# A change to a kernel

A Trainium2 kernel in Tile. Each change is traced through the code before it is run; then its result is given, and at the end why.

## The inputs

From the reference program:

~~~python
D_MODEL = 2048
BATCH = 1
SEQ = 256
DEPTH = 1
CHUNK = 64
Q_BLOCK = 128
N_MEM = 256
HG_HEADS = 16
HG_KDIM = 128
HG_VDIM = D_MODEL // HG_HEADS
HG_K = HG_HEADS * HG_KDIM
HG_V = HG_HEADS * HG_VDIM
MLA_HEADS = 16
Q_LORA = 512
KV_LORA = 512
QK_NOPE = 128
QK_ROPE = 64
V_HEAD = 128
MLA_QK = QK_NOPE + QK_ROPE
MLA_V = MLA_HEADS * V_HEAD
ROPE_THETA = 10000.0
XA_HEADS = 4
XA_HEAD_DIM = 128
XA_WIDTH = XA_HEADS * XA_HEAD_DIM
D_FF = 5632
FFN_RESIDUAL_WEIGHT = 0.5
EPS = 1e-6
IN_SPLITS = (HG_K, HG_K, HG_V, HG_V, Q_LORA, KV_LORA, QK_ROPE, D_MODEL, D_MODEL)
IN_DIM = HG_K + HG_K + HG_V + HG_V + Q_LORA + KV_LORA + QK_ROPE + D_MODEL + D_MODEL
kernel_name = 'hybrid_hgrn2_mla_macaron_sandwich_memory_block'
~~~

The reference program's inputs, by name, type and shape:

~~~text
x: float32 [1, 256, 2048]
mem: float32 [1, 256, 2048]
positions: int32 [1, 256]
hgrn_lb_logits: float32 [2, 2048]
ffn1_pre_g: float32 [1, 2048]
ffn1_w_gate: float32 [1, 2048, 5632]
ffn1_w_up: float32 [1, 2048, 5632]
ffn1_w_down: float32 [1, 5632, 2048]
ffn1_post_g: float32 [1, 2048]
mix_pre_g: float32 [1, 2048]
w_in: float32 [1, 2048, 13376]
hg_norm_g: float32 [1, 2048]
mla_q_norm_g: float32 [1, 512]
mla_w_q_up: float32 [1, 512, 3072]
mla_kv_norm_g: float32 [1, 512]
mla_w_kv_up: float32 [1, 512, 4096]
w_branch_a: float32 [1, 2048, 2048]
w_branch_b: float32 [1, 2048, 2048]
w_out: float32 [1, 2048, 2048]
mix_post_g: float32 [1, 2048]
xa_pre_g: float32 [1, 2048]
xa_mem_g: float32 [1, 2048]
xa_w_q: float32 [1, 2048, 512]
xa_w_k: float32 [1, 2048, 512]
xa_w_v: float32 [1, 2048, 512]
xa_w_o: float32 [1, 512, 2048]
xa_post_g: float32 [1, 2048]
ffn2_pre_g: float32 [1, 2048]
ffn2_w_gate: float32 [1, 2048, 5632]
ffn2_w_up: float32 [1, 2048, 5632]
ffn2_w_down: float32 [1, 5632, 2048]
ffn2_post_g: float32 [1, 2048]
~~~

## The kernel

This version passes the check below.

~~~python
import math
from contextlib import ExitStack
import concourse.bass as bass
import concourse.tile as tile
from concourse import mybir
from concourse._compat import with_exitstack
from concourse.masks import make_identity
F32 = mybir.dt.float32
F32R = mybir.dt.float32r
BF16 = mybir.dt.bfloat16
I32 = mybir.dt.int32
U8 = mybir.dt.uint8
AF = mybir.ActivationFunctionType
ALU = mybir.AluOpType
AX = mybir.AxisListType
P = 128
D = 2048
T = 256
KC = D // P
DFF = 5632
EPS = 1e-6
NBLK = DFF // 256
SEG = ((0, 12), (12, 22))
NEG = -1.0e30
SKEW = 2
HOLD = 1
TAIL = 5
WARM = 12
GCOL = {"ffn1": 0, "mix": 16, "xa": 32, "mem": 48, "ffn2": 64, "qn": 80, "kvn": 84, "hg": 88, "lb0": 104, "lb1": 120}
NGC = 136
GROW = {"ffn1": 0, "mix": 1, "xa": 2, "ffn2": 3}
class Layer:
    def __init__(self, ctx, tc, A):
        self.tc, self.nc, self.A = tc, tc.nc, A
        nc = self.nc
        ep = lambda name, bufs, **k: ctx.enter_context(tc.tile_pool(name=name, bufs=bufs, **k))
        self.cst = ep("cst", 1)
        self.small = ep("small", 4)
        self.wraw = ep("wraw", 4)
        self.wsp = ep("wsp", 3)
        self.xp = ep("xp", 4)
        self.hp = ep("hp", 4)
        self.sl = ep("sl", 1)
        self.t2 = ep("t2", 6)
        self.jk = ep("jk", 1)
        self.gb = ep("gb", 2)
        self.pg = ep("pg", 4, space=bass.MemoryType.PSUM)
        self.pm = ep("pm", 4, space=bass.MemoryType.PSUM)
        self.n = 0
        self.plan, self.at, self.ready = [], 0, 0
        self.spare = {}
        self.last_mm = None
        self.q = []
        self.pending = []
        self.later = []
        self.ident = self.cst.tile([P, P], F32, name="ident")
        make_identity(nc, self.ident)
        self.gc = self.cst.tile([P, NGC], F32, name="gc")
        nc.gpsimd.dma_start(out=self.gc, in_=A["gcol"])
    def nm(self, s):
        self.n += 1
        return f"{s}_{self.n}"
    SLOTS = {"A": 8, "B": 6, "G": 4, "C": 5}
    def slot(self, tag, s="s", dt=F32):
        return self.sl.tile([P, 1024], dt, name=self.nm(s), tag=tag, bufs=self.SLOTS[tag])
    def tmp(self, s="t", dt=F32):
        return self.t2.tile([P, 512], dt, name=self.nm(s), tag="t")
    def sm(self, n, s="m"):
        return self.small.tile([P, n], F32, name=self.nm(s), tag=f"sm{n}", bufs=8)
    def bank(self, s="pm"):
        return self.pm.tile([P, 512], F32, name=self.nm(s), tag="m")
    def feed(self, ahead):
        nc = self.nc
        while self.ready < min(self.at + ahead, len(self.plan)):
            src = self.plan[self.ready]
            spare = self.ready in self.spare
            n = src.shape[-1]
            raw = self.wraw.tile([P, n], F32, name=self.nm("raw"), tag="raw")
            nc.sync.dma_start(out=raw, in_=src)
            if spare:
                hi, lo = self.slot(self.spare[self.ready], "whi", F32R), self.slot(self.spare[self.ready], "wlo", F32R)
            else:
                hi = self.wsp.tile([P, n], F32R, name=self.nm("whi"), tag="whi")
                lo = self.wsp.tile([P, n], F32R, name=self.nm("wlo"), tag="wlo")
            self.last_hi = nc.scalar.activation(hi, raw, AF.Copy)
            nc.vector.tensor_tensor(lo, raw, hi.bitcast(F32), ALU.subtract)
            self.q.append((hi, lo))
            self.ready += 1
    def weights(self, behind=False):
        with self.tc.high_priority(), self.tc.issue_after(self.last_lo.ins) if behind else ExitStack():
            self.feed(1)
        self.at += 1
        return self.q.pop(0)
    def gemm(self, act, k0, k1, name="g", head=0, tail=0, warm=0):
        nc = self.nc
        ps = [self.pg.tile([P, 512], F32, name=self.nm(name), tag="g") for _ in range(2)]
        if warm:
            self.keep_warm(ps[1], warm)
        n = (k1 - k0) // 2
        groups = ([range(head)] if head else []) + [range(i, i + 1) for i in range(head, n - tail)] + ([range(n - tail, n)] if tail else [])
        for grp in groups:
            if grp[0] >= head and (grp[0] - head) % 2 == 0:
                self.settle(1)
            w = [self.weights(self.pending and grp[0] > head) for _ in grp]
            if self.later and self.later[0][0] <= self.at:
                with self.tc.issue_after(self.last_hi.ins):
                    self.later.pop(0)[1]()
            ks = [k0 + 2 * t + c for t in grp for c in range(2)]
            order = [(k, m) for k in ks for m in range(2)] if len(ks) == 2 else [(k, m) for m in range(2) for k in ks]
            for k, m in order:
                wh, wl = w[(k - ks[0]) // 2]
                c = slice(512 * ((k - k0) % 2), 512 * ((k - k0) % 2) + 512)
                ah, al = act(k, m)
                nc.tensor.matmul(ps[m], lhsT=ah, rhs=wh[:, c], start=(k == k0), stop=False)
                nc.tensor.matmul(ps[m], lhsT=ah, rhs=wl[:, c], start=False, stop=False)
                self.last_mm = nc.tensor.matmul(ps[m], lhsT=al, rhs=wh[:, c], start=False, stop=(k == k1 - 1))
        self.settle()
        return ps
    def keep_warm(self, ps, n):
        with self.tc.issue_after(self.last_mm.ins) if self.last_mm else ExitStack():
            for _ in range(n):
                self.nc.tensor.matmul(ps[:, :P], lhsT=self.ident, rhs=self.ident, start=True, stop=True)
    def rstd(self, ss, n, width):
        v = self.nc.vector
        a, y, t = self.sm(n, "ra"), self.sm(n, "ry"), self.sm(n, "rt")
        v.tensor_scalar(a, ss, 1.0 / width, EPS, ALU.mult, ALU.add)
        v.tensor_scalar(y.bitcast(I32), a.bitcast(I32), -0.5, 1597463007.0, ALU.mult, ALU.add)
        v.tensor_scalar(a, a, -0.5, None, ALU.mult)
        for i in range(3):
            if n == 1:
                v.scalar_tensor_tensor(t, y, a, y, ALU.mult, ALU.mult)
            else:
                v.tensor_tensor(t, y, y, ALU.mult)
                v.tensor_tensor(t, t, a, ALU.mult)
            v.scalar_tensor_tensor(y, t, 1.5, y, ALU.add, ALU.mult)
        return y
    def rstd_tile(self, ss, m, width):
        s = self.sm(1, "s1")
        self.nc.vector.tensor_reduce(s, ss[:, 4 * m : 4 * m + 4], axis=AX.X, op=ALU.add)
        return self.rstd(s, 1, width)
    def part_split(self, hi, lo, ps, scale=None):
        nc = self.nc
        if scale is not None:
            nc.scalar.activation(hi, ps, AF.Copy, scale=scale)
            nc.vector.scalar_tensor_tensor(lo, ps, scale, hi.bitcast(F32), ALU.mult, ALU.subtract)
        else:
            nc.scalar.activation(hi, ps, AF.Copy)
            nc.vector.tensor_tensor(lo, ps, hi.bitcast(F32), ALU.subtract)
    def gain_split(self, hi, lo, pieces):
        nc = self.nc
        for o, ps, g in pieces:
            ins = nc.scalar.activation(hi[:, o], ps, AF.Identity, scale=self.gc[:, g : g + 1])
        for o, ps, g in pieces:
            self.last_lo = nc.vector.scalar_tensor_tensor(lo[:, o], ps, self.gc[:, g : g + 1], hi[:, o].bitcast(F32), ALU.mult, ALU.subtract)
        return ins
    def turn(self, h, hi, lo):
        nc = self.nc
        b, o = self.tmp("hb"), self.tmp("hT")
        nc.vector.transpose(b, h)
        bv = b.rearrange("p (m c q t) -> p m c q t", m=2, c=2, q=4)
        ov = o.rearrange("p (c m x t) -> p m c x t", c=2, m=2, x=4)
        def strips(x):
            for q in range(4):
                nc.scalar.activation(ov[32 * q : 32 * q + 32, :, :, x, :], bv[32 * x : 32 * x + 32, :, :, q, :], AF.Copy)
        self.defer([lambda x=x: strips(x) for x in range(4)] + [lambda: self.part_split(hi, lo, o)])
    def defer(self, jobs):
        self.later += [(self.at + 3, f) for f in jobs]
    def turn_heads(self, ps, r, func, name, swap):
        nc = self.nc
        o = self.slot("A", name)
        ov = o.rearrange("p (c m x t) -> p m c x t", c=4, m=2, x=4)
        def strips(b, m, x):
            bv = b.rearrange("p (c q t) -> p c q t", c=4, q=4)
            for q in range(4):
                nc.scalar.activation(ov[32 * q : 32 * q + 32, m, :, x, :], bv[32 * x : 32 * x + 32, :, q, :], AF.Copy)
        for m in range(2):
            a, b = self.tmp("ta"), self.tmp("tb")
            nc.scalar.activation(a, ps[m], func, scale=r[m])
            nc.vector.transpose(b, a)
            self.defer([lambda b=b, m=(1 - m if swap else m), x=x: strips(b, m, x) for x in range(4)])
        return o
    def block_T(self, hi, lo, x, gcols=None, scale=None):
        for half in range(2):
            ps = self.bank("pT")
            for c in range(2):
                for m in range(2):
                    self.nc.tensor.transpose(
                        ps[:, c * 256 + m * P : c * 256 + m * P + P],
                        x[:, m * 512 + (2 * half + c) * P : m * 512 + (2 * half + c + 1) * P],
                        self.ident,
                    )
            if gcols is None:
                s = slice(512 * half, 512 * half + 512)
                self.part_split(hi[:, s], lo[:, s], ps, scale=scale)
            else:
                k = 2 * half
                ins = self.gain_split(hi, lo, [(slice(256 * (k + c), 256 * (k + c) + 256), ps[:, 256 * c : 256 * c + 256], gcols + k + c) for c in range(2)])
        return ins if gcols is not None else None
    def sumsq(self, ss_col, src, scale=1.0):
        junk = self.jk.tile([P, 512], BF16, name=self.nm("sq"), tag="jk")
        self.nc.scalar.activation(junk[:, : src.shape[-1]], src, AF.Square, scale=scale, accum_out=ss_col)
    def step(self, xs, which, ys=None, post=None):
        nc = self.nc
        hi = [self.hp.tile([P, 1024], F32R, name=self.nm("hh"), tag="hh") for _ in range(4)]
        lo = [self.hp.tile([P, 1024], F32R, name=self.nm("hl"), tag="hl") for _ in range(4)]
        ss = self.sm(8, "ss")
        def add(j, m, a, b):
            if ys is not None:
                v = slice(m * 512 + a, m * 512 + b)
                nc.vector.scalar_tensor_tensor(xs[j][:, v], ys[j][:, v], post[m][0], xs[j][:, v], ALU.mult, ALU.add)
        g0 = GCOL[which]
        for m in range(2):
            for half in range(2):
                add(0, m, 256 * half, 256 * half + 256)
                ps = self.bank("pT")
                for c in range(2):
                    a = m * 512 + (2 * half + c) * P
                    nc.tensor.transpose(ps[:, c * P : c * P + P], xs[0][:, a : a + P], self.ident)
                self.gain_split(hi[0], lo[0], [(slice((2 * half + c) * 256 + m * P, (2 * half + c) * 256 + m * P + P), ps[:, c * P : c * P + P], g0 + 2 * half + c) for c in range(2)])
        first, r, after, los = self.last_lo, [], [], {}
        def block(j):
            with self.tc.issue_after((los[1] if j == 3 else first).ins):
                for m in range(2):
                    if j == 3 and post is not None:
                        post[m][1]()
                    add(j, m, 0, 512)
                last = self.block_T(hi[j], lo[j], xs[j], gcols=g0 + 4 * j)
                los[j] = self.last_lo
                if j == HOLD:
                    after.append(last)
        def factors():
            with self.tc.issue_after(after[0].ins):
                for j in range(4):
                    for m in range(2):
                        self.sumsq(ss[:, m * 4 + j : m * 4 + j + 1], xs[j][:, m * 512 : m * 512 + 512])
            r.extend(self.rstd_tile(ss, m, D) for m in range(2))
        self.pending = [lambda j=j: block(j) for j in range(1, 4)] + [factors]
        return hi, lo, r
    def settle(self, n=4):
        for f in self.pending[:n]:
            f()
        self.pending = self.pending[n:]
    def load_gain(self, which, j):
        g = self.gb.tile([P, 512], F32, name=self.nm("gb"), tag="gb")
        self.nc.gpsimd.dma_start(out=g, in_=self.A["grow"][GROW[which] : GROW[which] + 1, 512 * j : 512 * j + 512].to_broadcast([P, 512]))
        return g
    def postnorm_block(self, j, m, g, y, src, ss, weight):
        self.sumsq(ss[:, m * 4 + j : m * 4 + j + 1], src)
        gain = lambda: self.nc.vector.scalar_tensor_tensor(y, src, weight, g, ALU.mult, ALU.mult)
        if j < 3:
            return gain()
        return self.rstd_tile(ss, m, D), gain
    def ffn(self, st, which, aside=None):
        nc = self.nc
        act, r = self.halves(st[0], st[1]), st[2]
        ys = [None] * 4
        ss, ry = self.sm(8, "ssy"), []
        for si, (b0, b1) in enumerate(SEG):
            quads = []
            for b in range(b0, b1):
                ps = self.gemm(act, 0, KC, "gu", head=SKEW if b == 0 else 0, warm=WARM if b == 0 else 0)
                if (b - b0) % 2 == 0:
                    tag = "A" if len(quads) < 4 else "B"
                    hi, lo = self.slot(tag, "fh", F32R), self.slot(tag, "fl", F32R)
                    quads.append((hi, lo))
                if b == 0 and aside:
                    with self.tc.issue_after(self.last_lo.ins):
                        aside()
                h = self.tmp("h")
                for m in range(2):
                    sg = self.tmp("sg")
                    nc.scalar.activation(sg[:, :256], ps[m][:, :256], AF.Silu, scale=r[m])
                    nc.vector.scalar_tensor_tensor(h[:, m * 256 : m * 256 + 256], ps[m][:, 256:], r[m], sg[:, :256], ALU.mult, ALU.mult)
                s = slice(512 * ((b - b0) % 2), 512 * ((b - b0) % 2) + 512)
                self.turn(h, hi[:, s], lo[:, s])
            fa = self.halves([q[0] for q in quads], [q[1] for q in quads])
            for j in range(4):
                ps = self.gemm(fa, 0, 2 * (b1 - b0), "dn", tail=TAIL if si == 1 and j == 3 else 0)
                if si == 0:
                    ys[j] = self.slot("G", "y")
                    for m in range(2):
                        nc.scalar.activation(ys[j][:, m * 512 : m * 512 + 512], ps[m], AF.Copy)
                else:
                    g = self.load_gain(which, j)
                    for m in range(2):
                        yv = ys[j][:, m * 512 : m * 512 + 512]
                        nc.vector.tensor_tensor(yv, ps[m], yv, ALU.add)
                        ry.append(self.postnorm_block(j, m, g, yv, yv, ss, 0.5))
        return ys, ry[-2:]
    def plan_ffn(self, which):
        gu, dn = self.A[which + "_gu"], self.A[which + "_dn"]
        for b0, b1 in SEG:
            self.plan += [gu[b, t] for b in range(b0, b1) for t in range(KC // 2)]
            self.plan += [dn[j, t] for j in range(4) for t in range(b0, b1)]
        n = len(self.plan)
        self.spare.update({n - 1 - i: "C" if i < 2 else "B" for i in range(4)})
    def load_x(self):
        xs = []
        for j in range(4):
            x = self.xp.tile([P, 1024], F32, name=self.nm("x"), tag="x")
            for m in range(2):
                with self.tc.high_priority():
                    self.nc.sync.dma_start(out=x[:, m * 512 : m * 512 + 512], in_=self.A["x"][m * P : m * P + P, 512 * j : 512 * j + 512])
            xs.append(x)
            with self.tc.high_priority():
                self.feed(2 * j + 2)
        return xs
    def finish(self, xs, ys, post, out):
        for m in range(2):
            for j in range(4):
                if j == 3:
                    post[m][1]()
                s = slice(m * 512, m * 512 + 512)
                self.nc.vector.scalar_tensor_tensor(ys[j][:, s], ys[j][:, s], post[m][0], xs[j][:, s], ALU.mult, ALU.add)
                eng = self.nc.sync if j % 2 == 0 else self.nc.scalar
                eng.dma_start(out=out[m * P : m * P + P, 512 * j : 512 * j + 512], in_=ys[j][:, s])
    def gemm_T(self, act, nk, name="gt"):
        nc = self.nc
        ps = [self.pg.tile([P, 512], F32, name=self.nm(name), tag="g") for _ in range(2)]
        for k in range(nk):
            if k % 2 == 0:
                wh, wl = self.weights()
            ah, al = act(k)
            for f in range(4):
                c = slice(512 * (k % 2) + f * P, 512 * (k % 2) + f * P + P)
                o = ps[f // 2][:, (f % 2) * 256 : (f % 2) * 256 + 256]
                first, last = k == 0 and f % 2 == 0, k == nk - 1 and f % 2 == 1
                nc.tensor.matmul(o, lhsT=wh[:, c], rhs=ah, start=first, stop=False)
                nc.tensor.matmul(o, lhsT=wh[:, c], rhs=al, start=False, stop=False)
                nc.tensor.matmul(o, lhsT=wl[:, c], rhs=ah, start=False, stop=last)
        return ps
    @staticmethod
    def whole(hi, lo):
        return lambda k: (hi[k // 4][:, (k % 4) * 256 : (k % 4) * 256 + 256], lo[k // 4][:, (k % 4) * 256 : (k % 4) * 256 + 256])
    @staticmethod
    def halves(hi, lo):
        return lambda k, m: (
            hi[k // 4][:, (k % 4) * 256 + m * P : (k % 4) * 256 + m * P + P],
            lo[k // 4][:, (k % 4) * 256 + m * P : (k % 4) * 256 + m * P + P],
        )
    def mixer_consts(self):
        nc, v, c = self.nc, self.nc.vector, self.cst
        self.lmask = c.tile([P, 12 * 64], U8, name="lmask")
        for i in range(2):
            lm = self.tmp("lm")
            nc.gpsimd.dma_start(out=lm[:, : 6 * 64], in_=self.A["lmask"][:, 384 * i : 384 * i + 384])
            v.tensor_copy(self.lmask[:, 384 * i : 384 * i + 384], lm[:, : 6 * 64])
        self.cut = c.tile([P, 256], F32, name="cut")
        nc.gpsimd.memset(self.cut, 1.0)
        for i in range(4):
            nc.gpsimd.memset(self.cut[:, 64 * i : 64 * i + 1], 0.0)
        self.amask = c.tile([P, 384], F32, name="amask")
        nc.gpsimd.memset(self.amask, 0.0)
        nc.gpsimd.memset(self.amask[0:64, 64:128], NEG)
        nc.gpsimd.memset(self.amask[0:64, 320:384], NEG)
        x0 = self.gc[:, GCOL["lb0"] : GCOL["lb0"] + 16]
        x1 = self.gc[:, GCOL["lb1"] : GCOL["lb1"] + 16]
        self.la, self.lc = c.tile([P, 16], F32, name="la"), c.tile([P, 16], F32, name="lc")
        m, e0, e1 = (c.tile([P, 16], F32, name=n) for n in ("lbm", "lbe0", "lbe1"))
        v.tensor_tensor(m, x0, x1, ALU.max)
        v.tensor_tensor(self.la, x0, m, ALU.subtract)
        v.tensor_tensor(self.lc, x1, m, ALU.subtract)
        nc.scalar.activation(e0, self.la, AF.Exp)
        nc.scalar.activation(e1, self.lc, AF.Exp)
        v.tensor_tensor(e0, e0, e1, ALU.add)
        nc.scalar.activation(e1, e0, AF.Ln)
        v.tensor_tensor(self.la, self.la, e1, ALU.subtract)
        v.tensor_tensor(self.lc, self.lc, e1, ALU.subtract)
        self.lca = c.tile([P, 16], F32, name="lca")
        v.tensor_tensor(self.lca, self.lc, self.la, ALU.subtract)
        pi = c.tile([P, 2], I32, name="posi")
        nc.gpsimd.dma_start(out=pi, in_=self.A["pos"])
        pf = c.tile([P, 2], F32, name="posf")
        v.tensor_copy(pf, pi)
        fr = c.tile([P, 32], F32, name="freq")
        nc.gpsimd.dma_start(out=fr, in_=self.A["invf"].to_broadcast([P, 32]))
        wk = self.tmp("ang")
        ang, n, tail, w = (wk[:, 64 * i : 64 * i + 64] for i in range(4))
        for m_ in range(2):
            v.tensor_scalar(ang[:, 32 * m_ : 32 * m_ + 32], fr, pf[:, m_ : m_ + 1], None, ALU.mult)
        magic = 12582912.0
        def parts(x, bits, count):
            out = []
            for _ in range(count):
                e = math.floor(math.log2(abs(x)))
                q = 2.0 ** (e - bits + 1)
                pz = math.floor(x / q) * q
                out.append(pz)
                x -= pz
            return out
        big = 2 * math.pi * 4096
        v.tensor_scalar(n, ang, 1.0 / big, magic, ALU.mult, ALU.add)
        v.tensor_scalar(n, n, -magic, None, ALU.add)
        bp = parts(big, 7, 5)
        for p_ in bp[:3]:
            v.scalar_tensor_tensor(ang, n, -p_, ang, ALU.mult, ALU.add)
        v.tensor_scalar(tail, n, -bp[3], None, ALU.mult)
        v.scalar_tensor_tensor(tail, n, -bp[4], tail, ALU.mult, ALU.add)
        v.tensor_scalar(n, ang, 1.0 / (2 * math.pi), magic, ALU.mult, ALU.add)
        v.tensor_scalar(n, n, -magic, None, ALU.add)
        sp = parts(2 * math.pi, 11, 4)
        for p_ in sp[:2]:
            v.scalar_tensor_tensor(ang, n, -p_, ang, ALU.mult, ALU.add)
        v.tensor_tensor(ang, ang, tail, ALU.add)
        for p_ in sp[2:]:
            v.scalar_tensor_tensor(ang, n, -p_, ang, ALU.mult, ALU.add)
        lim = 3.1415925
        self.sin2, self.cos2 = c.tile([P, 2, 64], F32, name="sin2"), c.tile([P, 2, 64], F32, name="cos2")
        for k, dst in ((0, self.sin2), (1, self.cos2)):
            if k == 1:
                v.tensor_scalar(ang, ang, math.pi / 2, None, ALU.add)
            v.tensor_scalar(w, ang, math.pi, None, ALU.is_gt)
            v.scalar_tensor_tensor(ang, w, -2 * math.pi, ang, ALU.mult, ALU.add)
            v.tensor_scalar(w, ang, -math.pi, None, ALU.is_lt)
            v.scalar_tensor_tensor(ang, w, 2 * math.pi, ang, ALU.mult, ALU.add)
            v.tensor_scalar(w, ang, lim, -lim, ALU.min, ALU.max)
            for h in range(2):
                nc.scalar.activation(dst[:, :, 32 * h : 32 * h + 32], w.rearrange("p (m f) -> p m f", m=2), AF.Sin)
    def rotary(self, out, src, m, nh):
        v = self.nc.vector
        a, b = self.tmp("ra"), self.tmp("rb")
        av, bv = (t[:, : nh * 64].rearrange("p (h d) -> p h d", d=64) for t in (a, b))
        cb = self.cos2[:, m : m + 1, :].to_broadcast([P, nh, 64])
        sb = self.sin2[:, m : m + 1, :].to_broadcast([P, nh, 64])
        v.tensor_tensor(av, src, cb, ALU.mult)
        v.tensor_tensor(bv, src, sb, ALU.mult)
        v.tensor_tensor(out[:, :, 0:32], av[:, :, 0:32], bv[:, :, 32:64], ALU.subtract)
        v.tensor_tensor(out[:, :, 32:64], av[:, :, 32:64], bv[:, :, 0:32], ALU.add)
    def latent(self, ps, r, gkey):
        nc = self.nc
        c, ss = self.slot("C", "c"), self.sm(2, "ss")
        for m in range(2):
            nc.scalar.activation(c[:, m * 512 : m * 512 + 512], ps[m], AF.Identity, scale=r[m])
            self.sumsq(ss[:, m : m + 1], ps[m], scale=r[m])
        r2 = self.rstd(ss, 2, 512)
        for m in range(2):
            nc.vector.tensor_scalar(c[:, m * 512 : m * 512 + 512], c[:, m * 512 : m * 512 + 512], r2[:, m : m + 1], None, ALU.mult)
        hi, lo = self.slot("B", "ch", F32R), self.slot("B", "cl", F32R)
        self.block_T(hi, lo, c, gcols=GCOL[gkey])
        return [hi], [lo]
    def key_pe(self, act, r):
        nc = self.nc
        ps = self.bank("kpe")
        wh, wl = self.weights()
        for k in range(KC):
            ah, al = act(k)
            c = slice(64 * k, 64 * k + 64)
            nc.tensor.matmul(ps[:64, :256], lhsT=wh[:, c], rhs=ah, start=(k == 0), stop=False)
            nc.tensor.matmul(ps[:64, :256], lhsT=wh[:, c], rhs=al, start=False, stop=False)
            nc.tensor.matmul(ps[:64, :256], lhsT=wl[:, c], rhs=ah, start=False, stop=(k == KC - 1))
        kt = self.tmp("kt")
        nc.vector.tensor_copy(kt[:64, :256], ps[:64, :256])
        pk = self.bank("pk")
        for m in range(2):
            nc.tensor.transpose(pk[:, m * 64 : m * 64 + 64], kt[:64, m * P : m * P + P], self.ident[:64, :64])
        kr = self.tmp("kr")
        k2 = self.tmp("k2")
        for m in range(2):
            nc.scalar.activation(kr[:, m * 64 : m * 64 + 64], pk[:, m * 64 : m * 64 + 64], AF.Identity, scale=r[m])
            for h in range(2):
                o = k2[:, m * P + h * 64 : m * P + h * 64 + 64].rearrange("p (h d) -> p h d", h=1)
                self.rotary(o, kr[:, m * 64 : m * 64 + 64].rearrange("p (h d) -> p h d", h=1), m, 1)
        pt = self.bank("pT")
        for m in range(2):
            nc.tensor.transpose(pt[:, m * P : m * P + P], k2[:, m * P : m * P + P], self.ident)
        self.kpeT = self.cst.tile([P, 512], F32, name="kpeT")
        nc.gpsimd.memset(self.kpeT, 0.0)
        for h in range(2):
            nc.vector.tensor_copy(self.kpeT[64 * h : 64 * h + 64, 256 * h : 256 * h + 256], pt[64 * h : 64 * h + 64, :256])
    def query_pe(self, ps):
        nc = self.nc
        out = self.slot("B", "qpeT")
        rot = [self.tmp("qr") for _ in range(2)]
        for m in range(2):
            self.rotary(rot[m].rearrange("p (h d) -> p h d", d=64), ps[m].rearrange("p (h d) -> p h d", d=64), m, 8)
        for half in range(2):
            pt = self.bank("pT")
            for c in range(2):
                for m in range(2):
                    nc.tensor.transpose(pt[:, c * 256 + m * P : c * 256 + m * P + P], rot[m][:, (2 * half + c) * P : (2 * half + c + 1) * P], self.ident)
            nc.scalar.activation(out[:, 512 * half : 512 * half + 512], pt, AF.Copy)
        return out
    def copies(self, ps, engine, tag="C"):
        out = self.slot(tag, "cp")
        for i in range(2):
            if engine == 0:
                self.nc.scalar.activation(out[:, 512 * i : 512 * i + 512], ps[i], AF.Copy)
            else:
                self.nc.vector.tensor_copy(out[:, 512 * i : 512 * i + 512], ps[i])
        return out
    def attend(self, g, qn, kn, qpe, value):
        nc = self.nc
        scale = 192.0 ** -0.5
        probs = []
        for h in range(4):
            c = 256 * h
            kc = 256 * (h % 2)
            pc = 256 * ((4 * g + h) // 2 % 4)
            ps = self.bank("sc")
            for m, n0 in ((0, 0), (1, P)):
                w = P + P * m
                o = ps[:, n0 : n0 + w]
                nc.tensor.matmul(o, lhsT=qn[:, c + m * P : c + m * P + P], rhs=kn[:, c : c + w], start=True, stop=False)
                nc.tensor.matmul(o, lhsT=qpe[:, pc + m * P : pc + m * P + P], rhs=self.kpeT[:, kc : kc + w], start=False, stop=True)
            s = self.tmp("s")
            nc.vector.scalar_tensor_tensor(s[:, :384], ps[:, :384], scale, self.amask, ALU.mult, ALU.add)
            mx, sums = self.sm(2, "mx"), self.sm(2, "su")
            for m, n0 in ((0, 0), (1, P)):
                nc.vector.tensor_reduce(mx[:, m : m + 1], s[:, n0 : n0 + P + P * m], axis=AX.X, op=ALU.max)
            nc.vector.tensor_scalar(mx, mx, -1.0, None, ALU.mult)
            for m, n0 in ((0, 0), (1, P)):
                sv = s[:, n0 : n0 + P + P * m]
                nc.scalar.activation(sv, sv, AF.Exp, bias=mx[:, m : m + 1], accum_out=sums[:, m : m + 1])
            nc.vector.reciprocal(sums, sums)
            for m, n0 in ((0, 0), (1, P)):
                sv = s[:, n0 : n0 + P + P * m]
                nc.vector.tensor_scalar(sv, sv, sums[:, m : m + 1], None, ALU.mult)
            probs.append(s)
        v = value()
        pts = []
        for h in range(4):
            pts.append(self.tmp("pT"))
            pt = self.bank("pT")
            for i in range(3):
                nc.tensor.transpose(pt[:, i * P : i * P + P], probs[h][:, i * P : i * P + P], self.ident)
            nc.scalar.activation(pts[h][:, :384], pt[:, :384], AF.Copy)
        hi, lo = self.slot("A", "obh", F32R), self.slot("A", "obl", F32R)
        for hp in range(2):
            po = self.bank("po")
            for hh in range(2):
                h = 2 * hp + hh
                o = po[:, hh * 256 : hh * 256 + 256]
                nc.tensor.matmul(o, lhsT=v[:, h * P : h * P + P], rhs=pts[h][:, 0:256], start=True, stop=False)
                nc.tensor.matmul(o[:, P:], lhsT=v[:, 512 + h * P : 512 + h * P + P], rhs=pts[h][:, 256:384], start=False, stop=True)
            self.part_split(hi[:, 512 * hp : 512 * hp + 512], lo[:, 512 * hp : 512 * hp + 512], po)
        return hi, lo
    def hgrn_units(self, g, act, r):
        nc = self.nc
        f = self.turn_heads(self.gemm(act, 0, KC, "hf"), r, AF.Identity, "f", False)
        q = self.turn_heads(self.gemm(act, 0, KC, "hq"), r, AF.Silu, "q", True)
        ps = self.gemm(act, 0, KC, "og")
        og = self.slot("A", "og")
        for m in range(2):
            nc.scalar.activation(og[:, m * 512 : m * 512 + 512], ps[m], AF.Silu, scale=r[m])
        ps = self.gemm(act, 0, KC, "hv")
        v = self.slot("A", "v")
        for m in range(2):
            nc.scalar.activation(v[:, m * 512 : m * 512 + 512], ps[m], AF.Identity, scale=r[m])
        return q, f, v, og
    def hgrn(self, g, q, f, v, og):
        nc, V, S = self.nc, self.nc.vector, self.nc.scalar
        h4 = lambda t: t.rearrange("p (h t) -> p h t", h=4)
        heads = [(slice(256 * h, 256 * h + 256), slice(4 * g + h, 4 * g + h + 1)) for h in range(4)]
        t1, t2 = self.slot("C", "t1"), self.slot("C", "t2")
        S.activation(t1, f, AF.Abs)
        pre = self.tc.keep_in_program_order(S.preload_act_table_set("natural_log_exp_and_others"))
        with self.tc.issue_after(pre.ins):
            S.activation(t1, t1, AF.Exp, scale=-1.0)
        S.activation(t1, t1, AF.Ln, bias=1.0)
        V.scalar_tensor_tensor(t1, f, 0.0, t1, ALU.min, ALU.subtract)
        for c, h in heads:
            S.activation(t2[:, c], t1[:, c], AF.Abs, bias=self.lca[:, h])
        S.activation(t2, t2, AF.Exp, scale=-1.0)
        S.activation(t2, t2, AF.Ln, bias=1.0)
        V.tensor_tensor(f, t1, f, ALU.subtract)
        for c, h in heads:
            V.tensor_scalar(t1[:, c], t1[:, c], self.lc[:, h], self.la[:, h], ALU.add, ALU.max)
        e = self.slot("C", "e")
        for c, h in heads:
            S.activation(e[:, c], f[:, c], AF.Exp, bias=self.lc[:, h])
        V.tensor_tensor(t1, t1, t2, ALU.add)
        b = self.slot("C", "b")
        for c, h in heads:
            V.tensor_tensor_scan(b[:, c], self.cut, t1[:, c], 0.0, ALU.mult, ALU.add)
        for c, h in heads:
            V.scalar_tensor_tensor(f[:, c], f[:, c], self.lc[:, h], b[:, c], ALU.add, ALU.subtract)
        sc = self.slot("C", "sc")
        for half in range(2):
            ps = self.bank("dg")
            for j in range(4):
                c = slice(512 * half + j * P, 512 * half + j * P + P)
                cq = slice(512 * half + (j ^ 1) * P, 512 * half + (j ^ 1) * P + P)
                nc.tensor.matmul(ps[:, j * P : j * P + P], lhsT=e[:, c], rhs=q[:, cq], start=True, stop=True)
            V.tensor_tensor(
                sc[:, 512 * half : 512 * half + 512].rearrange("p (j t) -> p j t", j=4),
                ps.rearrange("p (j t) -> p j t", j=4),
                self.ident.rearrange("p (o t) -> p o t", o=1).to_broadcast([P, 4, P]),
                ALU.mult,
            )
        for li, B in enumerate((1, 2, 4, 8, 16, 32, 64)):
            n = 64 // B
            pair = lambda t: t.rearrange("p (h x n w b) -> p h x n w b", h=4, x=2, w=2, b=B)
            flat = lambda t: t.rearrange("p (n w b) -> p n w b", w=2, b=B)
            bv, qv = pair(b), flat(q)
            k1, kq = e, self.slot("C", "e")
            ev, kv = pair(kq), flat(kq)
            if B == 1:
                for x in range(2):
                    S.activation(ev[:, :, x, :, 1, :], pair(t1)[:, :, 1 - x, :, 1, :], AF.Exp)
                S.activation(kv[:, :, 0, :], flat(k1)[:, :, 0, :], AF.Copy)
            else:
                ref = flat(b)[:, :, 0, B - 1 : B].to_broadcast([P, 512 // B, B])
                V.tensor_tensor(kv[:, :, 0, :], flat(f)[:, :, 0, :], ref, ALU.add)
                if B < 64:
                    for x in range(2):
                        V.tensor_tensor(
                            ev[:, :, x, :, 1, :], bv[:, :, 1 - x, :, 1, :],
                            bv[:, :, 1 - x, :, 0, B - 1 : B].to_broadcast([P, 4, n, B]), ALU.subtract,
                        )
                    S.activation(kq, kq, AF.Exp)
                else:
                    S.activation(kv[:, :, 0, :], kv[:, :, 0, :], AF.Exp)
                    for x in range(2):
                        S.activation(ev[:, :, x, :, 1, :], bv[:, :, 1 - x, :, 1, :], AF.Exp)
            V.tensor_tensor(kv[:, :, 1, :], kv[:, :, 1, :], qv[:, :, 1, :], ALU.mult)
            ps = self.bank("lv")
            for h in range(4):
                c = 256 * h
                nc.tensor.matmul(ps[:, h * P : h * P + P], lhsT=kq[:, c : c + P], rhs=kq[:, c + P : c + 2 * P], start=True, stop=True)
            pv = ps.rearrange("p (h n w b) -> p h n w b", h=4, w=2, b=B)
            if B < 64:
                for x in range(2):
                    c0 = 128 * li + 64 * x
                    mk = self.lmask[:, c0 : c0 + 64].rearrange("p (n b) -> p n b", b=B).unsqueeze(1).to_broadcast([P, 4, n, B])
                    V.copy_predicated(pair(sc)[:, :, x, :, 1 - x, :], mk, pv[:, :, :, 1 - x, :])
            else:
                S.activation(pair(sc)[0:64, :, 0, 0, 1, :], pv[0:64, :, 0, 1, :], AF.Copy)
                S.activation(pair(sc)[64:128, :, 1, 0, 0, :], pv[64:128, :, 0, 0, :], AF.Copy)
        scB = self.tmp("scB")
        pt = self.bank("pT")
        for h in range(4):
            nc.tensor.transpose(pt[:, h * P : h * P + P], sc[:, (2 * h + 1) * P : (2 * h + 2) * P], self.ident)
        S.activation(scB, pt, AF.Copy)
        c4 = lambda t: t.rearrange("p (h c t) -> p h c t", h=4, c=4)
        e = self.slot("C", "e")
        ev, bv, fv = c4(e), c4(b), c4(f)
        last = lambda c: bv[:, :, c, 63:64]
        l01 = self.sm(4, "l01")
        V.tensor_tensor(l01.unsqueeze(2), last(0), last(1), ALU.add)
        V.tensor_tensor(ev[:, :, 0, :], fv[:, :, 0, :], l01.unsqueeze(2).to_broadcast([P, 4, 64]), ALU.add)
        V.tensor_tensor(ev[:, :, 1, :], fv[:, :, 1, :], last(1).to_broadcast([P, 4, 64]), ALU.add)
        V.tensor_copy(ev[:, :, 2, :], bv[:, :, 2, :])
        V.tensor_tensor(ev[:, :, 3, :], bv[:, :, 3, :], last(2).to_broadcast([P, 4, 64]), ALU.add)
        S.activation(e, e, AF.Exp)
        qx, sx = self.tmp("qx"), self.tmp("sx")
        V.tensor_tensor(qx.rearrange("p (h t) -> p h t", h=4), h4(q)[:, :, :P], h4(e)[:, :, P:], ALU.mult)
        ps = self.bank("lx")
        for h in range(4):
            nc.tensor.matmul(ps[:, h * P : h * P + P], lhsT=e[:, 256 * h : 256 * h + P], rhs=qx[:, h * P : h * P + P], start=True, stop=True)
        S.activation(sx, ps, AF.Copy)
        po = [self.bank("o") for _ in range(2)]
        ss = self.sm(8, "sso")
        for m in range(2):
            for h in range(4):
                o = po[m][:, h * P : h * P + P]
                c = slice(h * P, h * P + P)
                nc.tensor.matmul(o, lhsT=scB[:, c] if m else sc[:, 2 * h * P : 2 * h * P + P], rhs=v[:, m * 512 + h * P : m * 512 + h * P + P], start=True, stop=(m == 0))
                if m == 1:
                    nc.tensor.matmul(o, lhsT=sx[:, c], rhs=v[:, c], start=False, stop=True)
            for h in range(4):
                self.sumsq(ss[:, 4 * m + h : 4 * m + h + 1], po[m][:, h * P : h * P + P])
        ro = self.rstd(ss, 8, P)
        on = self.slot("C", "on")
        for m in range(2):
            for h in range(4):
                c = slice(m * 512 + h * P, m * 512 + h * P + P)
                S.activation(on[:, c], po[m][:, h * P : h * P + P], AF.Identity, scale=ro[:, 4 * m + h : 4 * m + h + 1])
        V.tensor_tensor(on, on, og, ALU.mult)
        tag = "B" if g < 3 else "C"
        hi, lo = self.slot(tag, "oah", F32R), self.slot(tag, "oal", F32R)
        self.block_T(hi, lo, on, gcols=GCOL["hg"] + 4 * g)
        return hi, lo
    def gate(self, act, rh, tag):
        ps = self.gemm(act, 0, KC, "gate")
        o = self.slot(tag, "gt")
        for m in range(2):
            self.nc.scalar.activation(o[:, m * 512 : m * 512 + 512], ps[m], AF.Tanh, scale=rh[:, m : m + 1])
        return o
    def mixer(self, st):
        nc, V = self.nc, self.nc.vector
        hh, hl, r = st
        act, actT = self.halves(hh, hl), self.whole(hh, hl)
        cqT = self.latent(self.gemm(act, 0, KC, "cq", head=SKEW, warm=WARM), r, "qn")
        ckT = self.latent(self.gemm(act, 0, KC, "ck"), r, "kvn")
        rh = self.sm(2, "rh")
        for m in range(2):
            V.tensor_scalar(rh[:, m : m + 1], r[m], 0.5, None, ALU.mult)
        qpe = [self.query_pe(self.gemm(self.halves(*cqT), 0, 4, "qr")) for _ in range(2)]
        self.key_pe(actT, r)
        ob = []
        for g in range(4):
            qn = self.copies(self.gemm_T(self.whole(*cqT), 4, "qn"), 0)
            kn = self.copies(self.gemm_T(self.whole(*ckT), 4, "kn"), 1)
            value = lambda: self.copies(self.gemm(self.halves(*ckT), 0, 4, "vv"), 0, "G")
            ob.append(self.attend(g, qn, kn, qpe[g // 2], value))
        gb = [self.gate(act, rh, "G") for _ in range(4)]
        oa = []
        ys = gb
        oba = self.halves([o[0] for o in ob], [o[1] for o in ob])
        for j in range(4):
            ps = self.gemm(oba, 0, KC, "bb")
            for m in range(2):
                s = slice(m * 512, m * 512 + 512)
                V.scalar_tensor_tensor(gb[j][:, s], gb[j][:, s], 1.0, ps[m], ALU.add, ALU.mult)
        for g in range(4):
            gr = self.hgrn_units(g, act, r)
            oa.append(self.hgrn(g, *gr))
        ga = [self.gate(act, rh, "A") for _ in range(4)]
        oaa = self.halves([o[0] for o in oa], [o[1] for o in oa])
        hi = [self.hp.tile([P, 1024], F32R, name=self.nm("yh"), tag="hh") for _ in range(4)]
        lo = [self.hp.tile([P, 1024], F32R, name=self.nm("yl"), tag="hl") for _ in range(4)]
        for j in range(4):
            ps = self.gemm(oaa, 0, KC, "ba")
            for m in range(2):
                s = slice(m * 512, m * 512 + 512)
                V.scalar_tensor_tensor(ga[j][:, s], ga[j][:, s], 1.0, ps[m], ALU.add, ALU.mult)
                V.tensor_tensor(ys[j][:, s], ys[j][:, s], ga[j][:, s], ALU.add)
            self.block_T(hi[j], lo[j], ys[j], scale=0.5)
        mT = self.memory()
        return self.project(self.halves(hi, lo), KC, "mix"), mT
    def project(self, act, nk, which):
        ss, ry, ys = self.sm(8, "ssy"), [], []
        for j in range(4):
            ps = self.gemm(act, 0, nk, "wo", tail=min(SKEW, nk // 2) if j == 3 else 0)
            y = self.slot("G", "yo")
            g = self.load_gain(which, j)
            for m in range(2):
                ry.append(self.postnorm_block(j, m, g, y[:, m * 512 : m * 512 + 512], ps[m], ss, 1.0))
            ys.append(y)
        return ys, ry[-2:]
    def plan_mixer(self):
        A = self.A
        win = lambda u: [A["win"][u, t] for t in range(KC // 2)]
        pl = win(16) + win(17)
        short = lambda k, j: [A[k][j, t] for t in range(2)]
        pl += short("qup_r", 0) + short("qup_r", 1) + [A["wkpe"]]
        for g in range(4):
            pl += short("qup_n", g) + short("kup", g) + short("vup", g)
        for j in range(4):
            pl += win(22 + j)
        group = lambda g: win(4 + g) + win(g) + win(12 + g) + win(8 + g)
        full = lambda k: [A[k][j, t] for j in range(4) for t in range(KC // 2)]
        pl += full("wbb") + group(0) + group(1) + group(2) + group(3)
        for j in range(4):
            pl += win(18 + j)
        pl += full("wba") + full("wo")
        self.plan += pl
    def memory(self):
        nc = self.nc
        ms = []
        for j in range(4):
            x = self.slot("B", "mem")
            for m in range(2):
                nc.sync.dma_start(out=x[:, m * 512 : m * 512 + 512], in_=self.A["mem"][m * P : m * P + P, 512 * j : 512 * j + 512])
            ms.append(x)
        ss = self.sm(8, "ss")
        for j in range(4):
            for m in range(2):
                self.sumsq(ss[:, m * 4 + j : m * 4 + j + 1], ms[j][:, m * 512 : m * 512 + 512])
        s2 = self.sm(2, "s2")
        nc.vector.tensor_reduce(s2, ss.rearrange("p (m j) -> p m j", m=2), axis=AX.X, op=ALU.add)
        r = self.rstd(s2, 2, D)
        hi, lo = [], []
        for j in range(4):
            for m in range(2):
                s = slice(m * 512, m * 512 + 512)
                nc.scalar.activation(ms[j][:, s], ms[j][:, s], AF.Identity, scale=r[:, m : m + 1])
            hi.append(self.slot("A", "mh", F32R))
            lo.append(self.slot("A", "ml", F32R))
            self.block_T(hi[j], lo[j], ms[j], gcols=GCOL["mem"] + 4 * j)
        return hi, lo
    def xattn(self, st, mT):
        nc, V, S = self.nc, self.nc.vector, self.nc.scalar
        self.settle()
        hh, hl, r = st
        scale = 128.0 ** -0.5
        rs, nrs = self.sm(2, "rs"), self.sm(2, "nrs")
        for m in range(2):
            V.tensor_scalar(rs[:, m : m + 1], r[m], scale, None, ALU.mult)
            V.tensor_scalar(nrs[:, m : m + 1], r[m], -scale, None, ALU.mult)
        kT = self.copies(self.gemm_T(self.whole(*mT), KC, "xk"), 1)
        qT = self.copies(self.gemm_T(self.whole(hh, hl), KC, "xq"), 0)
        probs = []
        for h in range(4):
            c = 256 * h
            ps = self.bank("sc")
            for m in range(2):
                nc.tensor.matmul(ps[:, 256 * m : 256 * m + 256], lhsT=qT[:, c + m * P : c + m * P + P], rhs=kT[:, c : c + 256], start=True, stop=True)
            mx, su = self.sm(2, "mx"), self.sm(2, "su")
            V.tensor_reduce(mx, ps.rearrange("p (m k) -> p m k", m=2), axis=AX.X, op=ALU.max)
            V.tensor_tensor(mx, mx, nrs, ALU.mult)
            s = self.tmp("s")
            for m in range(2):
                S.activation(s[:, 256 * m : 256 * m + 256], ps[:, 256 * m : 256 * m + 256], AF.Exp, scale=rs[:, m : m + 1], bias=mx[:, m : m + 1], accum_out=su[:, m : m + 1])
            V.reciprocal(su, su)
            for m in range(2):
                V.tensor_scalar(s[:, 256 * m : 256 * m + 256], s[:, 256 * m : 256 * m + 256], su[:, m : m + 1], None, ALU.mult)
            probs.append(s)
        pts = []
        for h in range(4):
            pts.append(self.tmp("pT"))
            pt = self.bank("pT")
            for kt in range(2):
                for m in range(2):
                    nc.tensor.transpose(pt[:, kt * 256 + m * P : kt * 256 + m * P + P], probs[h][:, m * 256 + kt * P : m * 256 + kt * P + P], self.ident)
            S.activation(pts[h], pt, AF.Copy)
        v = self.copies(self.gemm(self.halves(*mT), 0, KC, "xv"), 0)
        hi, lo = self.slot("B", "xoh", F32R), self.slot("B", "xol", F32R)
        po = [self.bank("po") for _ in range(2)]
        for kt in range(2):
            for h in range(4):
                nc.tensor.matmul(
                    po[h // 2][:, (h % 2) * 256 : (h % 2) * 256 + 256], lhsT=v[:, kt * 512 + h * P : kt * 512 + h * P + P],
                    rhs=pts[h][:, kt * 256 : kt * 256 + 256], start=(kt == 0 and h % 2 == 0), stop=(kt == 1 and h % 2 == 1),
                )
        for hp in range(2):
            self.part_split(hi[:, 512 * hp : 512 * hp + 512], lo[:, 512 * hp : 512 * hp + 512], po[hp])
        return self.project(self.halves([hi], [lo]), 4, "xa")
    def plan_xattn(self):
        A = self.A
        for k in ("xak", "xaq", "xav"):
            self.plan += [A[k][0, t] for t in range(KC // 2)]
        self.plan += [A["xao"][j, t] for j in range(4) for t in range(2)]
        n = len(self.plan)
        self.spare.update({n - 1: "C", n - 2: "C"})
@with_exitstack
def kernel_body(ctx, tc, A, out):
    L = Layer(ctx, tc, A)
    L.plan_ffn("ffn1")
    L.plan_mixer()
    L.plan_xattn()
    L.plan_ffn("ffn2")
    xs = L.load_x()
    y = L.ffn(L.step(xs, "ffn1"), "ffn1", L.mixer_consts)
    y, mT = L.mixer(L.step(xs, "mix", *y))
    y = L.xattn(L.step(xs, "xa", *y), mT)
    y = L.ffn(L.step(xs, "ffn2", *y), "ffn2")
    L.finish(xs, *y, out)
def kernel(**inputs):
    import numpy as np
    import concourse.bacc as bacc
    from concourse.bass_utils import run_bass_kernel_spmd
    get = lambda n: np.asarray(inputs[n])
    w = lambda n: get(n)[0]
    def pack(a):
        k, n = a.shape
        return np.ascontiguousarray(a.reshape(k // 256, 2, P, n // 512, 512).transpose(3, 0, 2, 1, 4)).reshape(n // 512, k // 256, P, 1024)
    def pair(a, b):
        k = a.shape[0]
        return pack(np.concatenate([a.reshape(k, -1, 256), b.reshape(k, -1, 256)], axis=2).reshape(k, -1))
    col = lambda a: a.reshape(-1, P).T
    win = w("w_in")
    ends = np.cumsum([0, 2048, 2048, 2048, 2048, 512, 512, 64, 2048, 2048])
    sec = [win[:, ends[i] : ends[i + 1]] for i in range(9)]
    qup = w("mla_w_q_up").reshape(512, 16, 192)
    kvup = w("mla_w_kv_up").reshape(512, 16, 256)
    lb = get("hgrn_lb_logits")
    freq = np.array(
        [1065353216, 1061157137, 1058010522, 1054337179, 1050798235, 1047712803, 1043732615, 1040747895,
         1036831949, 1033475085, 1030116802, 1026341397, 1023510243, 1019364175, 1016180025, 1012562930,
         1008981770, 1005959600, 1001931932, 998911607, 995049016, 991652109, 988353832, 984533390,
         981668463, 977573004, 974350870, 970790693, 967166816, 964208661, 960132947, 957076594], np.int32,
    ).view(np.float32).reshape(1, 32)
    lmask = np.zeros((P, 6, 2, 64), np.float32)
    for li, B in enumerate((1, 2, 4, 8, 16, 32)):
        for i in range(64):
            blk = i // B
            lmask[blk * 2 * B : blk * 2 * B + B, li, 0, i] = 1
            lmask[blk * 2 * B + B : blk * 2 * B + 2 * B, li, 1, i] = 1
    arrays = {
        "x": get("x")[0],
        "mem": get("mem")[0],
        "pos": get("positions")[0].reshape(2, P).T,
        "invf": freq,
        "lmask": lmask.reshape(P, 768),
        "gcol": np.concatenate(
            [col(w(n)) for n in ("ffn1_pre_g", "mix_pre_g", "xa_pre_g", "xa_mem_g", "ffn2_pre_g", "mla_q_norm_g", "mla_kv_norm_g", "hg_norm_g")]
            + [col(lb[0]), col(lb[1])], axis=1,
        ),
        "grow": np.stack([w(n) for n in ("ffn1_post_g", "mix_post_g", "xa_post_g", "ffn2_post_g")]),
        "ffn1_gu": pair(w("ffn1_w_gate"), w("ffn1_w_up")),
        "ffn1_dn": pack(w("ffn1_w_down")),
        "ffn2_gu": pair(w("ffn2_w_gate"), w("ffn2_w_up")),
        "ffn2_dn": pack(w("ffn2_w_down")),
        "win": np.concatenate([pack(sec[i]) for i in (0, 1, 2, 3, 4, 5, 7, 8)]),
        "wkpe": sec[6].reshape(KC, P, 64).transpose(1, 0, 2).reshape(P, 1024),
        "qup_n": pack(qup[:, :, :128].reshape(512, 2048)),
        "qup_r": pack(qup[:, :, 128:].reshape(512, 1024)),
        "kup": pack(kvup[:, :, :128].reshape(512, 2048)),
        "vup": pack(kvup[:, :, 128:].reshape(512, 2048)),
        "wba": pack(w("w_branch_a")),
        "wbb": pack(w("w_branch_b")),
        "wo": pack(w("w_out")),
        "xaq": pack(w("xa_w_q")),
        "xak": pack(w("xa_w_k")),
        "xav": pack(w("xa_w_v")),
        "xao": pack(w("xa_w_o")),
    }
    nc = bacc.Bacc("TRN2", target_bir_lowering=False, num_devices=1)
    feed, A = {}, {}
    for n, a in arrays.items():
        a = np.ascontiguousarray(a)
        feed[f"in_{n}_dram"] = a
        A[n] = nc.dram_tensor(f"in_{n}_dram", a.shape, mybir.dt.from_np(a.dtype), kind="ExternalInput").ap()
    out = nc.dram_tensor("out_0_dram", (T, D), F32, kind="ExternalOutput").ap()
    with tile.TileContext(nc, schedule_with_timeline_sim=True) as tc:
        kernel_body(tc, A, out)
    res = run_bass_kernel_spmd(nc, [feed], core_ids=[0])
    return res.results[0]["out_0_dram"].reshape(1, T, D)
~~~

## The check

Each version is built for the chip and then run in the instruction-level simulator with its race detector on. The run must end, and the outputs must be finite and agree with the reference within bounds. A version can fail by a data race, a semaphore race, a deadlock, NaN or inf, wrong values, a read of memory that it has not written, or a refusal by the build. The simulator fills memory that was never written with NaN and refuses most reads of bytes that still belong to an earlier tile. Tile gives a tile its slot at its first write; tiles of one tag take their slots in the order in which the code first writes them, while other ready work may be reordered; a deadlock over slots is found when the kernel is built. The race detector takes semaphore waits and drains, with what follows from them, as order. Queue order serves between TensorE's matmuls and transposes, except in the row-tile case below; on another engine it does not order a compute instruction's write after an earlier compute instruction's read, whatever the distance. It also counts as data races, when nothing orders them, two engines on one PSUM bank and 32-partition quadrant, reads included; two matmuls from different row tiles of one tiling mode into one bank and quadrant; and two Pool instructions in which different Q7 cores both read or both write the same 16 partitions, the cores being counted from each operand's start partition. A wait on an engine's compute instruction covers its earlier compute instructions. Most reads of SBUF or PSUM bytes last written under another tensor's name are refused, padding included.

## Change 1, to the kernel above

~~~diff
--- before.py
+++ after.py
@@ -165,19 +165,24 @@
         self.defer([lambda x=x: strips(x) for x in range(4)] + [lambda: self.part_split(hi, lo, o)])
     def defer(self, jobs):
         self.later += [(self.at + 3, f) for f in jobs]
-    def turn_heads(self, ps, r, func, name, swap):
+    def turn_heads(self, ps, r, name, swap):
         nc = self.nc
         o = self.slot("A", name)
         ov = o.rearrange("p (c m x t) -> p m c x t", c=4, m=2, x=4)
-        def strips(b, m, x):
+        def strips(b, m, half):
             bv = b.rearrange("p (c q t) -> p c q t", c=4, q=4)
-            for q in range(4):
-                nc.scalar.activation(ov[32 * q : 32 * q + 32, m, :, x, :], bv[32 * x : 32 * x + 32, :, q, :], AF.Copy)
+            for x in (2 * half, 2 * half + 1):
+                for q in range(4):
+                    to, src = ov[32 * q : 32 * q + 32, m, :, x, :], bv[32 * x : 32 * x + 32, :, q, :]
+                    if (x + q) % 2 == 0:
+                        nc.scalar.activation(to, src, AF.Copy)
+                    else:
+                        nc.vector.tensor_copy(to, src)
         for m in range(2):
             a, b = self.tmp("ta"), self.tmp("tb")
-            nc.scalar.activation(a, ps[m], func, scale=r[m])
+            nc.scalar.activation(a, ps[m], AF.Identity, scale=r[m])
             nc.vector.transpose(b, a)
-            self.defer([lambda b=b, m=(1 - m if swap else m), x=x: strips(b, m, x) for x in range(4)])
+            self.defer([lambda b=b, m=(1 - m if swap else m), x=x: strips(b, m, x) for x in range(2)])
         return o
     def block_T(self, hi, lo, x, gcols=None, scale=None):
         for half in range(2):
@@ -536,16 +541,18 @@
         return hi, lo
     def hgrn_units(self, g, act, r):
         nc = self.nc
-        f = self.turn_heads(self.gemm(act, 0, KC, "hf"), r, AF.Identity, "f", False)
-        q = self.turn_heads(self.gemm(act, 0, KC, "hq"), r, AF.Silu, "q", True)
+        q = self.turn_heads(self.gemm(act, 0, KC, "hq"), r, "q", True)
         ps = self.gemm(act, 0, KC, "og")
         og = self.slot("A", "og")
         for m in range(2):
-            nc.scalar.activation(og[:, m * 512 : m * 512 + 512], ps[m], AF.Silu, scale=r[m])
+            nc.scalar.activation(og[:, m * 512 : m * 512 + 512], ps[m], AF.Identity, scale=r[m])
+        f = self.turn_heads(self.gemm(act, 0, KC, "hf"), r, "f", False)
         ps = self.gemm(act, 0, KC, "hv")
         v = self.slot("A", "v")
         for m in range(2):
             nc.scalar.activation(v[:, m * 512 : m * 512 + 512], ps[m], AF.Identity, scale=r[m])
+        nc.scalar.activation(q, q, AF.Silu)
+        nc.scalar.activation(og, og, AF.Silu)
         return q, f, v, og
     def hgrn(self, g, q, f, v, og):
         nc, V, S = self.nc, self.nc.vector, self.nc.scalar
@@ -738,7 +745,7 @@
             pl += short("qup_n", g) + short("kup", g) + short("vup", g)
         for j in range(4):
             pl += win(22 + j)
-        group = lambda g: win(4 + g) + win(g) + win(12 + g) + win(8 + g)
+        group = lambda g: win(g) + win(12 + g) + win(4 + g) + win(8 + g)
         full = lambda k: [A[k][j, t] for j in range(4) for t in range(KC // 2)]
         pl += full("wbb") + group(0) + group(1) + group(2) + group(3)
         for j in range(4):
~~~

### Trace

**Step 1. The hunks.**
- Hunk 1, `turn_heads`: the `func` parameter goes. The PSUM read always uses `AF.Identity`. `strips` takes `half` and covers two values of `x`. Half of the 32-partition copies move to `nc.vector.tensor_copy`. Deferred jobs per call fall from 8 to 4. It touches tag "A" tile `o` and tag "t" tiles `a` and `b`.
- Hunk 2, `hgrn_units`: gemm order becomes hq, og, hf, hv. `og` is written by Identity. Two in-place Silu activations on `q` and `og` are added after `v`.
- Hunk 3, `plan_mixer`: `group` becomes `win(g) + win(12 + g) + win(4 + g) + win(8 + g)`.

**Step 2. Are the arguments of the new calls consistent?** The signature is `turn_heads(self, ps, r, name, swap)`. The calls pass `(gemm, r, "q", True)` and `(gemm, r, "f", False)`, and no other caller is printed. The lambda still names its variable `x`, but passes it positionally to `half`. For x=0, `(2 * half, 2 * half + 1)` gives 0, 1; for x=1 it gives 2, 3. With two `m`, four `x` and four `q`, 32 blocks are written, each of 32 partitions by 4·32 columns. That is 128 partitions × 1024 columns, so the whole of `o` is covered once.

**Step 3. Shapes and legality of the VectorE copy.** `ov` is "p m c x t" with t=32, so `ov[32*q:32*q+32, m, :, x, :]` is [32, 4, 32] with column strides 256 and 1. `bv[32*x:32*x+32, :, q, :]` is [32, 4, 32] with strides 128 and 1. Both are FP32 and in SBUF, and partitions come from dim 0 only. Starts are 0, 32, 64 and 96 with 32 partitions each, so none runs past 128. Input and output start in different quadrants. Does that matter? The Trainium skill's page on VectorE treats an output quadrant that differs from the last one as something that holds the instruction until earlier ones finish, not as an error. Its hang rule starts from an instruction with two SBUF tensor inputs in different quadrants, and a copy has one input. Source and destination are different tiles, so the 2-port mode's split of the pattern meets no overlap.

**Step 4. Do weights match the gemms?** `win` concatenates sections 0, 1, 2, 3, 4, 5, 7, 8, four units each for the first four. Units 0–3 are section 0 (query), 4–7 section 1 (forget), 8–11 section 2 (value), 12–15 section 3 (output gate). The new list gives g, 12+g, 4+g, 8+g. The code calls hq, og, hf, hv. The old pairing was hf←4+g, hq←g, og←12+g, hv←8+g, so each name keeps its unit. Each gemm takes 8 entries, and the group total is still 32, so later entries do not move.

**Step 5. Is `q` complete when its Silu is traced, and `f` complete before `hgrn`?** A dependency exists only on writes traced earlier, so the job count decides. Let `self.at` be A after hq. `defer` stores A+3 for the four jobs. In the og gemm `head=0, tail=0`, so there are eight single groups, and `at` is A+1 to A+8 after `weights`. One job pops at each of A+3, A+4, A+5 and A+6. The queue is then empty.

After hf, `at` is A+24-8 = A+16, and the jobs carry A+19. The hv gemm pops them at A+19 to A+22. Its last groups A+23 and A+24 find nothing. So both `q` and `f` are fully traced before `nc.scalar.activation(q, q, AF.Silu)`.

Could leftovers delay this? The earlier source is the ffn1 `turn`, with five jobs. The following `dn` gemm has 10 or 12 groups and drains them before the mixer. For g=1 to 3 the previous group left none. The count holds for every g.

**Step 6. Values.** Formerly `q = Silu(r·ps)`, then transpose and strips. Now it is Identity(r·ps), moved, then Silu. Silu is elementwise, and the fp32 tile holds the same scaled value that the function would have received. The swap expression is unchanged. `og` is natural layout, scaled then Silu in place. The first consumer of `q` in `hgrn` is the "dg" matmul, and of `og` it is `V.tensor_tensor(on, on, og, ALU.mult)`; both come after. `f` never had a nonlinear function here.

**Step 7. Tag "A" order and slots.** First writes in code order are now q (strips in og gemm), og (after that gemm), f (strips in hv gemm), v. The allocation count stays at four per group against `"A": 8`. The eight `obh`/`obl` tiles are last read in the "bb" gemms, before group 0. At g=2, q needs a slot from group 0, whose tiles are last read in `hgrn(0, ...)`, traced earlier. No first write needs a release that comes later in code order.

**Step 8. Tag "t".** Each `turn_heads` makes four tiles, two `a` and two `b`. The `a` tiles free after the transpose and the `b` tiles after their strips. With q drained before hf's tiles appear, at most the two `b` tiles of one call wait on deferred work, against 6 slots. Previously f's last two jobs overlapped q's tiles, so pressure drops.

**Step 9. Can `issue_after` close a cycle?** Strips are traced under `self.tc.issue_after(self.last_hi.ins)`, and `last_hi` is a ScalarE activation. The edge goes only to instructions of that engine; the VectorE copies get none, and remain free to run when `b` is ready. Every edge points to an earlier instruction, so program order remains a valid schedule.

**Step 10. Races from two writers of one tile.** ScalarE and VectorE write disjoint blocks of `o`, chosen by `(x + q) % 2`. Each reads `b`, written by the VectorE transpose. The same-engine read by `tensor_copy` after `transpose` is a case in which the VectorE page says the drain does not protect. Here the kernel has no hand-made semaphores; Tile records accesses to `b` and adds the wait. The in-place Silu reads all of `q`, so it depends on both engines' strips. Reuse of the slot waits for all accessors. No new access touches PSUM: `ps[m]` and `ps` are still read by ScalarE only.

**Step 11. Activation tables.** The Silus now stand just before Abs and `preload_act_table_set(...)`. The preload is kept in program order, and Exp is issued after it. Before the change Silus were also traced ahead of it. The ScalarE page says a pass places a load ahead of every activation that needs one, so a move would cost time, not values. The internals of `keep_in_program_order` are not printed.

**Step 12. Weighing.** No fault was found. The riskiest new access is the whole-tile `activation(q, q, AF.Silu)`, which needs all strips traced before it. It is closed by `self.later += [(self.at + 3, f) ...]` with four jobs against six popping groups in the og gemm. The cross-quadrant VectorE copies come second, closed by their single input and 32-partition extent. The forecast is that the version passes.

Verdict before the run: it passes the check (chance of passing: 91 in 100).

### Result

The version passed the check.

## Why change 1 passed

A near version read memory that it had not written, or went out of bounds:

~~~text
RuntimeError: Attempt to read data for sbuf tensor f_1729_9414 (id: 1566) accessed memory that's potentially conflicting with
  - obh_1319_7170 (line 65, id: 1212)
~~~

From that version to this one:

~~~diff
--- before.py
+++ after.py
@@ -166,17 +166,22 @@
     def defer(self, jobs):
         self.later += [(self.at + 3, f) for f in jobs]
-    def turn_heads(self, ps, r, func, name, swap):
+    def turn_heads(self, ps, r, name, swap):
         nc = self.nc
         o = self.slot("A", name)
         ov = o.rearrange("p (c m x t) -> p m c x t", c=4, m=2, x=4)
-        def strips(b, m, x):
+        def strips(b, m, half):
             bv = b.rearrange("p (c q t) -> p c q t", c=4, q=4)
-            for q in range(4):
-                nc.scalar.activation(ov[32 * q : 32 * q + 32, m, :, x, :], bv[32 * x : 32 * x + 32, :, q, :], AF.Copy)
+            for x in (2 * half, 2 * half + 1):
+                for q in range(4):
+                    to, src = ov[32 * q : 32 * q + 32, m, :, x, :], bv[32 * x : 32 * x + 32, :, q, :]
+                    if (x + q) % 2 == 0:
+                        nc.scalar.activation(to, src, AF.Copy)
+                    else:
+                        nc.vector.tensor_copy(to, src)
         for m in range(2):
             a, b = self.tmp("ta"), self.tmp("tb")
-            nc.scalar.activation(a, ps[m], func, scale=r[m])
+            nc.scalar.activation(a, ps[m], AF.Identity, scale=r[m])
             nc.vector.transpose(b, a)
-            self.defer([lambda b=b, m=(1 - m if swap else m), x=x: strips(b, m, x) for x in range(4)])
+            self.defer([lambda b=b, m=(1 - m if swap else m), x=x: strips(b, m, x) for x in range(2)])
         return o
     def block_T(self, hi, lo, x, gcols=None, scale=None):
@@ -537,14 +542,16 @@
     def hgrn_units(self, g, act, r):
         nc = self.nc
-        q = self.turn_heads(self.gemm(act, 0, KC, "hq"), r, AF.Silu, "q", True)
+        q = self.turn_heads(self.gemm(act, 0, KC, "hq"), r, "q", True)
         ps = self.gemm(act, 0, KC, "og")
         og = self.slot("A", "og")
         for m in range(2):
-            nc.scalar.activation(og[:, m * 512 : m * 512 + 512], ps[m], AF.Silu, scale=r[m])
-        f = self.turn_heads(self.gemm(act, 0, KC, "hf"), r, AF.Identity, "f", False)
+            nc.scalar.activation(og[:, m * 512 : m * 512 + 512], ps[m], AF.Identity, scale=r[m])
+        f = self.turn_heads(self.gemm(act, 0, KC, "hf"), r, "f", False)
         ps = self.gemm(act, 0, KC, "hv")
         v = self.slot("A", "v")
         for m in range(2):
             nc.scalar.activation(v[:, m * 512 : m * 512 + 512], ps[m], AF.Identity, scale=r[m])
+        nc.scalar.activation(q, q, AF.Silu)
+        nc.scalar.activation(og, og, AF.Silu)
         return q, f, v, og
     def hgrn(self, g, q, f, v, og):
~~~

The weak point is the number of deferred jobs against the gemm groups that trace them before `hgrn` reads `f`. By the code, `defer` stamps jobs `self.at + 3`, and `gemm` pops at most one due job per group. The `hv` gemm has eight groups, so only six can pop.

In the near version `turn_heads` made four jobs per `m`, eight in all, and `f` already stood directly before `hv`. Six were traced. The last two, `m=1` with x=2 and x=3, were not traced when `S.activation(t1, f, AF.Abs)` read the whole tile. Those bytes still belonged to `obh_1319_7170`, an earlier tag "A" tile, and the message names exactly `f_1729_9414` against it.

Here `for x in (2 * half, 2 * half + 1)` with `for x in range(2)` makes four jobs, which pop in the third to sixth `hv` groups, so `f` is complete. `q` likewise finishes inside the `og` gemm, before its in-place Silu.

The starting kernel also had eight jobs. Its order protected it: `f` came first, its two leftovers popped in the first two `og` groups, and `q`'s two leftovers popped in `hv`. The deciding rule is in the code; the message confirms its breach. Behaviour on a chip is not run.

The trace in hindsight. The forecast was right. Step 5 decided it: four jobs at A+19 pop at A+19 to A+22, inside `hv`, which ends at A+24. Step 12 names `activation(q, q, AF.Silu)` as the riskiest access; the near version broke on `f`, which step 5 also closed with the same count. The pass settles, for the simulator, the mixed ScalarE and VectorE strips of step 10 and the slot order of step 7. Step 11 rested partly on `keep_in_program_order`, whose internals are not printed.

To carry over. When a change reorders gemms or alters how many jobs are deferred, count the due jobs against the groups that can pop them, one per group from the third group after the `defer` on, before the first whole-tile read. An unpopped write is not in the traced program at that read, so no dependency can cover it.
